# A change to a kernel

A Trainium2 kernel in Tile. Each change is traced through the code before it is run; then its result is given, and at the end why.

## The inputs

From the reference program:

~~~python
D_MODEL = 1024
BATCH = 1
SEQ = 256
DEPTH = 2
PLE_DIM = 256
NSA_HEADS = 8
NSA_HEAD_DIM = 64
NSA_GROUPS = 2
NSA_Q_PER_GROUP = NSA_HEADS // NSA_GROUPS
CMP_BLOCK = 32
CMP_STRIDE = 16
CMP_HIDDEN = 4 * NSA_HEAD_DIM
SLC_BLOCK = 64
N_SELECT = 16
WINDOW = 512
Q_BLOCK = 128
RET_HEADS = 4
RET_HEAD_DIM = 128
RET_CHUNK = 128
ROPE_BASE = 10000.0
D_FF = 4 * D_MODEL
EPS = 1e-6
MASK_VALUE = -1e30
FORCE_SCORE = 1e4
NSA_Q_W = NSA_HEADS * NSA_HEAD_DIM
NSA_KV_W = NSA_GROUPS * NSA_HEAD_DIM
NSA_GATE_W = 3 * NSA_HEADS
RET_W = RET_HEADS * RET_HEAD_DIM
IN_SPLITS = (NSA_Q_W, NSA_KV_W, NSA_KV_W, NSA_KV_W, NSA_KV_W, NSA_KV_W, NSA_KV_W, NSA_GATE_W,
             RET_W, RET_W, RET_W, RET_W, D_MODEL, D_MODEL)
D_IN = sum(IN_SPLITS)
N_META = 16
BLOCK = 128
PAD = BLOCK - N_META
ROPE_THETA = 10000.0
NORM_EPS = 1e-6
MASK_VALUE_2 = -1e30
MLA_HEADS = 8
MLA_Q_LORA = 256
MLA_KV_LORA = 128
MLA_NOPE = 64
MLA_ROPE = 32
MLA_V = 64
MLA_QK = MLA_NOPE + MLA_ROPE
SB_HEADS = 8
def setup_inputs(seed=0):
    out = dict(first_inputs(seed))
    for name, value in second_inputs(seed + 1).items():
        if name != "x":
            out[name + "_2"] = value
    return out
def setup_inputs(seed=0):
    import zlib
    import numpy as np
    out = dict(_drawn_inputs(seed))
    spreads = {}
    factors = {'nsa_q_norm': 4.635,
     'nsa_k_norm': 4.069,
     'cmp_pos_k': 8.0,
     'cmp_pos_v': 3.13,
     'norm_ple': 3.335,
     'ln1_g_2': 6.541,
     'mla_cq_norm_g_2': 8.0,
     'mla_ckv_norm_g_2': 8.0,
     'mla_q_norm_g_2': 8.0,
     'mla_k_norm_g_2': 8.0,
     'diff_q_norm_g_2': 8.0,
     'diff_k_norm_g_2': 8.0,
     'diff_lambda_2': 8.0,
     'diff_out_norm_g_2': 8.0,
     'gate_b_2': 8.0,
     'ln2_g_2': 3.762}
    for name, (base, spread) in spreads.items():
        noise = np.random.default_rng([zlib.crc32(name.encode()), seed]).standard_normal(out[name].shape)
        drawn = base * np.exp(spread * noise) if base else spread * noise
        out[name] = __import__('jax').numpy.asarray(drawn.astype(out[name].dtype))
    for name, factor in factors.items():
        out[name] = (out[name] * factor).astype(out[name].dtype)
    return out
~~~

## The kernel

This version passes the check below. Parts that the changes do not touch are left out, as marked.

~~~python
import math
from contextlib import ExitStack, nullcontext
import numpy as np
import concourse.bass as bass
import concourse.tile as tile
from concourse import mybir
F32 = mybir.dt.float32
F32R = mybir.dt.float32r
AF = mybir.ActivationFunctionType
ALU = mybir.AluOpType
AX = mybir.AxisListType
PSUM = bass.MemoryType.PSUM
P = 128
D = 1024
S = 256
T2 = 272
NM = 16
EPS = 1e-6
NEG = -1e30
def constants():
    f = np.float32
    parts, where, at = [], {}, 0
# ... lines 23 to 49 left out
    sc = 128.0 ** -0.5
# ... lines 51 to 61 left out
    for nm, half, d in (("d", 32, 64), ("m", 16, 32)):
        iv = np.exp(f(-math.log(10000.0)) * (f(2.0) * np.arange(half, dtype=f) / f(d))).astype(f)
        a = (p2[:, None] * iv[None, :]).astype(f)
        for fn, g in (("cos", np.cos), ("sin", np.sin)):
# ... lines 66 to 86 left out
class Null:
    def __getattr__(self, n):
        return self
    def __call__(self, *a, **k):
        return self
    def __getitem__(self, i):
        return self
    def __enter__(self):
        return self
    def __exit__(self, *a):
        return False
# ... lines 98 to 119 left out
    for _ in gen:
# ... lines 121 to 125 left out
RAW, HILO = 3, 4
# ... lines 127 to 129 left out
class Kernel:
    def __init__(self, tc, A, C, out, ctx, plan=None, n1=0, dbg=None):
        self.dry = plan is None
        self.n1 = n1
        self.plan = [] if self.dry else plan
        self.A, self.out, self.dbg = A, out, dbg or {}
        self.tc, self.nc = tc, tc.nc
        self.wi = self.wdone_ = self.nsplit = self.ndma = 0
        self.raws, self.tiles = {}, {}
# ... lines 139 to 145 left out
        self.ps = pool("ps", 2, space=PSUM)
        self.cons = self.cp.tile([P, CONST.shape[1] - N1], F32, name="cons")
        self.ident = self.c("ident")
# ... lines 149 to 151 left out
    def c(self, name, rows=P):
        o, n = CAT[name]
        return self.cons1[:rows, o:o + n] if o < N1 else self.cons[:rows, o - N1:o - N1 + n]
    def acc(self, name="acc"):
        return self.ps.tile([P, 512], F32, name=name, tag="acc", bufs=4)
    def pt(self, name="pt"):
        return self.ps.tile([P, 512], F32, name=name, tag="t", bufs=2)
    def sx(self, name="sx"):
        return self.ps.tile([P, 512], F32, name=name, tag="s", bufs=2)
    def tt(self, out, a, b, op):
        self.nc.vector.tensor_tensor(out, a, b, op)
    def split(self, hi, lo, src, scale=None):
        nc = self.nc
        if scale is None:
            nc.scalar.copy(hi, src)
            return nc.vector.tensor_tensor(lo, src, hi.bitcast(F32), ALU.subtract)
        nc.scalar.mul(hi, src, scale)
        return nc.vector.scalar_tensor_tensor(lo, src, scale, hi.bitcast(F32), ALU.mult, ALU.subtract)
    def small(self, n, name="sm"):
        return self.hp.tile([P, 16], F32, name=name, tag="sm", bufs=24)[:, :n]
    def rsqrt(self, ss, p, n, mul, add, out=None):
        nc = self.nc
        v = self.small(n)[:p]
        r = self.small(n)[:p] if out is None else out
        nc.vector.tensor_scalar(v, ss, mul, add, ALU.mult, ALU.add)
        nc.gpsimd.tensor_tensor(r, v, self.half[:p, :n], ALU.pow)
        return r
    def act_tables(self, k):
        if self.dry:
            return Null()
        return self.nc.scalar.add_instruction(mybir.InstLoadActFuncSet(
            name=self.nc.get_next_instruction_name(), engine=mybir.EngineType.Activation, act_func_set_id=k, ins=[], outs=[]))
    def mm3(self, out, l, r, start, stop):
        mm = self.nc.tensor.matmul
        mm(out, l[0], r[0], start=start, stop=False)
        mm(out, l[0], r[1], start=False, stop=False)
        mm(out, l[1], r[0], start=False, stop=stop)
    def behind(self):
# ... lines 190 to 196 stand in the diff
        else:
            raw = self.wp.tile([P, 1024], F32, name="raw", tag="raw", bufs=RAW)
        self.nc.sync.dma_start(raw[:, :a * n].rearrange("p (a n) -> p a n", n=n), src)
        self.raws[j] = raw
# ... lines 201 to 208 stand in the diff
            lo = self.ap.tile([P, 1024], F32R, name="wlo", tag=f"wlox{e}")
        else:
            hi = self.wp.tile([P, 1024], F32R, name="whi", tag="whi", bufs=HILO)
            lo = self.wp.tile([P, 1024], F32R, name="wlo", tag="wlo", bufs=HILO)
        m = a * n
        self.last = self.split(hi[:, :m], lo[:, :m], raw[:, :m])
        v = lambda t: t[:, :m].rearrange("p (a n) -> p a n", n=n)
        self.tiles[j] = (v(hi), v(lo))
        self.nsplit += 1
    def ahead(self):
        return self.wdone_ + HILO - 1 + (XHILO if self.wdone_ + HILO + XHILO <= self.n1 else 0)
    def pump(self, upto):
        n = len(self.plan)
        while self.nsplit < min(upto, n):
            if self.ndma <= self.nsplit:
                self.wdma()
# ... lines 225 to 236 stand in the diff
    def wdone(self):
        self.wdone_ += 1
        if not self.dry:
            self.pump(self.ahead())
    def tick(self):
        if self.pend and self.pend[0][0] <= 0:
            self.pend.pop(0)[1]()
        self.pend = [(n - 1, f) for n, f in self.pend]
    def flush(self):
        while self.pend:
            self.pend.pop(0)[1]()
    def cols(self, name, i, c0, n, act, evict, lead=False, nk=8, bank=None):
        bank = bank or self.acc
        ps = [bank(), bank()]
        ld = lambda u: self.wload(lambda A: A[name][i][u * 256:(u + 1) * 256, c0:c0 + n].rearrange("(a p) n -> p a n", p=P), 2, n)
# ... lines 252 to 257 left out
        if lead:
            ws = []
            for u in range(nu):
                ws.append(ld(u))
                go(u, ws[u], 0)
# ... lines 263 to 266 left out
            for u in range(nu):
                go(u, ws[u], 1)
                self.wdone()
# ... lines 270 to 282 left out
        ps = {}
# ... lines 284 to 340 left out
    def gains(self, names):
# ... lines 342 to 344 left out
        at = 0
        for nm, w in names:
# ... lines 347 to 350 left out
        pt = self.pt()
        nc.tensor.transpose(pt[:, :n], rows[:n], self.ident[:n, :n])
        nc.vector.tensor_copy(g, pt[:, :n])
        at = 0
        for nm, w in names:
# ... lines 356 to 358 left out
    def put_T(self, src, t, c, dst, scale=None, raw=None):
        pt = self.pt() if t == 0 or raw is None else self.sx()
# ... lines 361 to 371 left out
    def gained(self, x, t, c, g, dst, raw=None):
# ... lines 373 to 387 left out
        for n, src, m in (("rh", "r", 0.5), ("ev", "v", EPS), ("ev64", "v", 64 * EPS), ("vp", "v", 1.0 / P)):
# ... lines 389 to 431 left out
    def heads_rstd(self, src, n, d, mul, add, out=None):
# ... lines 433 to 438 left out
    def block1(self, i, x, h, st, consts, before_gate, finish):
        nc, A, ap, sp = self.nc, self.A, self.ap, self.sp
        T = range(2)
        gq = sp.tile([P, 1], F32, name="gq", tag="gq")
        gk = sp.tile([P, 1], F32, name="gk", tag="gk")
        for t_, nm in ((gq, "nsa_q_norm"), (gk, "nsa_k_norm")):
# ... lines 445 to 447 left out
        for o, nm in ((0, "cmp_pos_k"), (1, "cmp_pos_v")):
# ... lines 449 to 452 left out
        for nm in "kv":
# ... lines 454 to 463 left out
        V = [ap.tile([P, 2, P], F32, name=f"vnsa{t}", tag=f"vnsa{t}") for t in T]
# ... lines 465 to 505 left out
        def ev_rg(t, ps):
            th = sp.tile([P, 512], F32, name="th", tag="A", bufs=2)
            nc.scalar.activation(th, ps, AF.Tanh, scale=st[t]["rh"])
# ... lines 509 to 511 left out
        def ev_m(a, c):
            def ev(t, ps):
# ... lines 514 to 516 left out
                nc.scalar.activation(d[:, c * 512:(c + 1) * 512], ps, AF.Tanh, scale=st[t]["rh"])
# ... lines 518 to 522 left out
        for t in T:
            for a, nm in enumerate(("rcos", "rsin")):
                nc.gpsimd.tensor_scalar(crt[t][:, a], self.c(nm)[:, t * 64:(t + 1) * 64], st[t]["r"], None, ALU.mult)
        fill1 = chain(cg(0, 512, ev_q), cg(1024, 280, ev_w))
        fill2 = chain(cg(1304, 512, rope_ev("q")), cg(1816, 512, rope_ev("k")), cg(2328, 512,
                      lambda t, ps: nc.scalar.mul(rv[t], ps, st[t]["r"])), cg(2840, 512, ev_rg))
        fill3 = chain(*[cg(3352 + D + c * 512, 512, ev_m(1, c)) for c in T])
        fill4 = chain(*[cg(3352 + c * 512, 512, ev_m(0, c)) for c in T])
        kvT = ap.tile([P, 4, S], F32, name="kvT", tag="kvT")
        qT = ap.tile([P, 4, S], F32, name="qT", tag="qT")
        kT = ap.tile([P, 2, 2, S], F32, name="kT", tag="kT")
        cm = {}
        def kv_prep():
            yield 2.0
            for t in T:
                pt = self.pt()
                for a in range(4):
                    nc.tensor.transpose(pt[:, a * P:(a + 1) * P], kvd[t][:, a].rearrange("p b d -> p (b d)"), self.ident)
# ... lines 541 to 548 stand in the diff
                    kv5 = kvT[pr, 2 * o:2 * o + 2].rearrange("p g (n j two) -> p g n j two", n=16, two=2)
                    for jh in range(2):
                        for gg in range(2):
                            nc.vector.tensor_tensor(
# ... lines 553 to 560 stand in the diff
            yield 3.0
            for t in T:
                pt = self.pt()
                for a in range(4):
                    nc.tensor.transpose(pt[:, a * P:(a + 1) * P], kn[t][:, a].rearrange("p b d -> p (b d)"), self.ident)
                nc.scalar.mul(kT[:, :, :, t * P:(t + 1) * P], pt.rearrange("p (b g n) -> p b g n", b=2, g=2), gk)
                pt = self.sx()
                for a in range(4):
                    nc.tensor.transpose(pt[:, a * P:(a + 1) * P], qn[t][:, a * P:(a + 1) * P], self.ident)
# ... lines 570 to 604 stand in the diff
            for o in range(2):
                for a in range(2):
                    nc.tensor.matmul(pc[:32, o * 64:(o + 1) * 64], yT[:, o, a * 32:(a + 1) * 32], w2s[o][:, a], start=a == 0, stop=a == 1)
            vc = sp.tile([32, 64], F32, name="vc", tag="vc", bufs=1)
            nc.scalar.copy(vc, pc[:32, 64:128])
            s = sp.tile([32, 64], F32, name="sqc", tag="sqc", bufs=1)
            ss = self.small(1)[:32]
            nc.scalar.activation(s, pc[:32, :64], AF.Square, accum_out=ss)
            r = self.rsqrt(ss, 32, 1, 1.0 / 64, EPS)
# ... lines 614 to 617 left out
            nc.tensor.transpose(pt[:, :32], kd.rearrange("p a d -> p (a d)"), self.ident[:32, :32])
# ... lines 619 to 621 left out
            for j in range(2):
                pr = slice(j * 64, j * 64 + 64)
                nc.scalar.mul(kcT[pr, :, j * 16:(j + 1) * 16], pt[pr, :32].rearrange("p (g n) -> p g n", g=2), gk[pr])
# ... lines 625 to 627 left out
            cm["kcT"], cm["vb"] = kcT, vb
            yield 2.6
            PcT = sp.tile([P, S], F32, name="PcT", tag="PcT", bufs=1)
            es = []
            for t in T:
                sx = self.sx()[:, :P]
                for hp in range(4):
                    nc.tensor.matmul(sx[:, hp * 32:(hp + 1) * 32], qT[:, hp, t * P:(t + 1) * P], kcT[:, hp // 2], start=True, stop=True)
                e = sp.tile([P, 8, 16], F32, name="ce", tag="ce")
                m = self.small(8)
                bc = lambda a: a.unsqueeze(2).to_broadcast([P, 8, 16])
                bh = lambda nm, n: self.c(nm)[:, t * 16:(t + 1) * 16].unsqueeze(1).to_broadcast([P, n, 16])
                self.tt(e, sx.rearrange("p (h n) -> p h n", h=8), bh("cadd", 8), ALU.add)
                self.tt(e, e, bc(rq[t]), ALU.mult)
                nc.vector.tensor_reduce(m, e, axis=AX.X, op=ALU.max)
# ... lines 643 to 646 left out
                s_ = self.small(8)
# ... lines 648 to 661 left out
        def retention():
# ... lines 663 to 676 left out
            for t in T:
                sx = self.sx()
# ... lines 679 to 690 left out
            ys = []
            for t in T:
                sx = self.sx()
# ... lines 694 to 696 left out
                src = sx.rearrange("p (h e) -> p h e", h=4)
                if t:
                    self.tt(y, px.rearrange("p (h e) -> p h e", h=4), self.c("xi").unsqueeze(2).to_broadcast([P, 4, P]), ALU.mult)
                    self.tt(y, y, src, ALU.add)
                    src = y
# ... lines 702 to 714 left out
        def nsa(ya):
            Ps, PTs, stt = {}, {}, {}
            def s_stage(c, t):
                g = c // 2
                K = P * (t + 1)
                sxs = [self.sx() for _ in range(2)]
                for j in range(2):
                    pr = slice(j * 64, j * 64 + 64)
# ... lines 723 to 730 left out
                s_ = self.small(16)
# ... lines 732 to 741 left out
                for j in range(2):
                    for br in range(2):
                        k = 2 * j + br
                        nc.scalar.activation(pe[j][:, br], pe[j][:, br], AF.Exp, bias=nm[:, k:k + 1], scale=rqc[:, j:j + 1],
                                             accum_out=sm[:, k:k + 1])
                Ps[c, t], stt[c, t] = pe, s_
            def n_stage(c):
                for t in T:
                    s_ = stt.pop((c, t))
# ... lines 751 to 762 left out
            def t_stage(c):
# ... lines 764 to 778 left out
                e1 = sp.tile([P, 4, P], F32, name="e1p", tag="e1p", bufs=2)
                nc.vector.tensor_copy(e1, p1.rearrange("p (b n) -> p b n", b=4))
                PTs[c] = (e0, e1)
            def v_stage(c):
                po = self.acc("po")
                e0, e1 = PTs.pop(c)
                g = c // 2
                gs = slice(g * 64, g * 64 + 64)
# ... lines 787 to 863 left out
        drain(self.ff("", i, h2, slice(0, S), ev2, sp))
# ... lines 865 to 874 left out
        ps = [self.acc("pa")[:wd[m], :n] for m in range(2)]
# ... lines 876 to 906 left out
    def col_sums(self, acc, tiles, mul, add, out=None):
        nc = self.nc
        pt = self.pt()
        n = len(tiles)
        v = self.small(4) if out is None else out
        for j, (q0, nq) in enumerate(tiles):
# ... lines 913 to 925 left out
        pt = self.pt()
        n = tiles[-1][0] + tiles[-1][1]
        f = tiles[0][0]
        for j, (q0, nq) in enumerate(tiles):
# ... lines 930 to 945 left out
        for k, fn in enumerate(("cos", "sin")):
# ... lines 947 to 959 left out
    def block2(self, i, xT, h, head, sqa, rows, last, h_next):
        nc, A, tc, hp, bp = self.nc, self.A, self.tc, self.hp, self.bp
        TL = [(0, 16), (16, 128), (144, 128)]
        QL = TL[1:] if last else TL
        f0 = QL[0][0]
        nq_ = T2 - f0
        QS = slice(f0, T2)
        OS = slice(0, nq_)
        x0 = 16 - f0
        mm = nc.tensor.matmul
# ... lines 970 to 988 left out
        with ExitStack() as cx:
# ... lines 990 to 1047 left out
            fl = {}
# ... lines 1049 to 1075 left out
            def natural_v(vT, name):
                V = [ap.tile([P, 512], F32, name=f"{name}{j}", tag=f"V{j}") for j in range(3)]
# ... lines 1078 to 1103 left out
            mqT = ap.tile([P, 8, T2], F32, name="mqT", tag="mqT")
            mkT = ap.tile([P, 8, T2], F32, name="mkT", tag="mkT")
            Vm = [ap.tile([P, 512], F32, name=f"Vm{j}", tag=f"V{j}") for j in range(3)]
            qsc = ap.tile([P, 2, 3, 8], F32, name="qsc", tag="qsc")
            vq_ = ap.tile([P, 4], F32, name="vq", tag="vq")
            def natural(fn, nkc, n, k0, evict, js):
                w = self.wload(fn, nkc, n)
                for j in js:
                    q0, nq = TL[j]
# ... lines 1113 to 1117 left out
            def mla_prep():
# ... lines 1119 to 1128 left out
                for j, (q0, nq) in enumerate(TL):
                    src = pt[:nq, j * 32:(j + 1) * 32]
# ... lines 1131 to 1149 left out
                def n1(w_):
# ... lines 1151 to 1156 left out
                    nc.vector.tensor_reduce(ss, sq, axis=AX.X, op=ALU.add)
                    if z_ == "k":
                        rs[w_] = self.rsqrt(ss, nq, 8, 1.0 / 96, krs[:nq, j:j + 1])
                    else:
                        self.rsqrt(ss, nq, 8, 1.0, vq[:nq, j:j + 1], qsc[:nq, 0, j])
                def n2(w_):
                    z_, j = work[w_]
                    nq = TL[j][1]
# ... lines 1165 to 1173 left out
                def n3(w_):
                    z_, j = work[w_]
                    q0, nq = TL[j]
                    z, dst, g = (k96[j][:nq], mkT, g96[:96, 1:2]) if z_ == "k" else (q96[j][:nq], mqT, g96[:96, 0:1])
                    for hh in range(2):
                        pt = self.pt()
                        for a in range(4):
                            nc.tensor.transpose(pt[:96, a * P:a * P + nq], z[:, hh * 4 + a], self.ident[:nq, :nq])
                        nc.scalar.mul(dst[:96, hh * 4:hh * 4 + 4, q0:q0 + nq], pt[:96].rearrange("p (a n) -> p a n", a=4)[:, :, :nq], g)
                nw = len(work)
                for s in range(nw + 2):
                    if s < nw:
                        n1(s)
                    if 1 <= s < nw + 1:
                        n2(s - 1)
                    if 2 <= s:
                        n3(s - 2)
                    if s == 0:
                        natural(uq(0, 512), 2, 512, 0, ev_q(0, 512), JQ)
                        natural(uq(512, 256), 2, 256, 0, ev_q(512, 256), JQ)
# ... lines 1194 to 1223 stand in the diff
                nc.vector.reciprocal(s_[:, 10:12], s_[:, 7:9])
            def tr_stage(pe, x):
                pt = self.pt()
                nc.tensor.transpose(pt[:, :P], pe[:, 16:144], self.ident)
                nc.tensor.transpose(pt[:, P:2 * P], pe[:, 176:304], self.ident)
                nc.tensor.transpose(pt[:, 2 * P:3 * P], pe[:, 304:432], self.ident)
                ea = sp.tile([P, 384], F32, name="ea", tag="ea", bufs=4)
                if x:
                    nc.scalar.copy(ea, pt[:, :384])
                else:
                    nc.vector.tensor_copy(ea, pt[:, :384])
                return ea
            def meta_T(PM, nh):
                pt = self.pt()
                aM = sp.tile([P, T2], F32, name="aM", tag="aM", bufs=1)[:nh * 16, :nq_]
                for j, (q0, nq) in enumerate(TL):
                    if isq(j):
                        nc.tensor.transpose(pt[:nh * 16, q0 - f0:q0 - f0 + nq], PM[j][:nq, :nh].rearrange("p h k -> p (h k)"), self.ident[:nq, :nq])
                nc.scalar.copy(aM, pt[:nh * 16, :nq_])
                return aM
            PARTS = [(j, o_, n_) for j, o_, n_ in ((0, 144, 0), (1, 0, 128), (2, 160, 256)) if isq(j)]
            oA = outT("oA")
            def mla_attn():
                PM = new_PM()
                oX = ap.tile([P, 4, S], F32, name="oX", tag="oX")
                vb = meta_v(Vm, 8, 64)
                E, EA = {}, {}
                for s in range(10):
                    if 1 <= s < 9:
                        hd = s - 1
                        pe, s_ = E[hd]
                        rc_stage(s_)
                        for j, o_, n_ in PARTS:
                            nq = TL[j][1]
                            r = s_[:nq, 9 + j:10 + j]
                            nc.gpsimd.tensor_scalar(PM[j][:nq, hd], pe[:nq, o_:o_ + 16], r, None, ALU.mult)
                            if n_:
# ... lines 1261 to 1279 stand in the diff
                    yield 2.8
                aM = meta_T(PM, 8)
                yield 2.8
                for c in range(4):
                    join(oA, vb, aM, oX, c)
            sq_ = ap.tile([P, 4, T2], F32, name="sbq", tag="cqh")
            sk_ = ap.tile([P, 4, T2], F32, name="sbk", tag="cql")
            vT = ap.tile([P, 4, T2], F32, name="vT", tag="cq")
            fill_sb = chain(*[win(416 + b * 256, ev_scaled(sq_, 2 * b, 0.125, ts=QS), ts=QS) for b in range(2)],
                            *[win(928 + b * 256, ev_scaled(sk_, 2 * b)) for b in range(2)],
                            *[win(1440 + b * 256, ev_scaled(vT, 2 * b, raw=True)) for b in range(2)])
            def sb_attn(oB):
                V = natural_v(vT, "Vs")
                vb = meta_v(V, 8, 64)
                oX = ap.tile([P, 4, S], F32, name="oX", tag="oX")
# ... lines 1295 to 1297 left out
                for c in range(4):
                    for hh in range(2):
                        pr = slice(hh * 64, hh * 64 + 64)
                        nc.gpsimd.tensor_copy(KB[pr, c, (2 * c + hh) * 16:(2 * c + hh + 1) * 16], sk_[pr, c, :NM])
                with tc.issue_after(fl["tanh"].ins):
                    ld = self.act_tables(LN_EXP)
                Y = self.acc("Y")[:, :nq_]
                sy = kbs[:, 512:512 + nq_]
                X, SA, SS = {}, {}, {}
                def soft(Z, a):
                    nc.scalar.activation(a, Z, AF.Abs)
# ... lines 1309 to 1340 stand in the diff
                        if f0 == 0:
# ... lines 1342 to 1370 stand in the diff
            dpre = {}
            def fill_diff():
                dpre["qk"] = pre = ap.tile([P, 8, T2], F32, name="dpre", tag="q96")
                dpre["v"] = dv = ap.tile([P, 4, T2], F32, name="dvT", tag="k96")
                for b in range(4):
                    ts = QS if b < 2 else slice(0, T2)
                    yield from win(1952 + b * 256, ev_scaled(pre, 2 * b, raw=True, ts=ts), ts=ts)
                for b in range(2):
                    yield from win(2976 + b * 256, ev_scaled(dv, 2 * b, raw=True))
            def diff_prep():
                pre = dpre["qk"]
                for nm, tg in (("k", "mkT"), ("q", "mqT")):
                    dT[nm] = ap.tile([P, 4, T2], F32, name="dT" + nm, tag=tg)
# ... lines 1384 to 1388 left out
                def n1(w_):
                    nm, j = work[w_]
                    q0, nq = TL[j]
                    o = 0 if nm == "q" else 4
                    pt = self.pt()
                    for a in range(4):
                        nc.tensor.transpose(pt[:nq, a * P:(a + 1) * P], pre[:, o + a, q0:q0 + nq], self.ident)
                    pv = pt[:nq].rearrange("p (n d) -> p n d", n=8)
                    sq = sp.tile([P, 8, 96], F32, name="sqm", tag="sqm", bufs=1)[:nq, :, :64]
                    nc.scalar.activation(sq, pv, AF.Square)
                    ss = self.small(8)[:nq]
                    nc.vector.tensor_reduce(ss, sq, axis=AX.X, op=ALU.add)
                    z = zs[w_] = sp.tile([P, 8, 64], F32, name="dz", tag="pe2", bufs=5)[:nq]
                    self.rope_gained(z.rearrange("p n (a d) -> p n a d", a=2), pv.rearrange("p n (a d) -> p n a d", a=2),
# ... lines 1403 to 1405 left out
                    else:
                        self.rsqrt(ss, nq, 8, 1.0, ve[:nq, 4 + j:5 + j], qsc[:nq, 1, j])
# ... lines 1408 to 1413 left out
                def n3(w_):
                    nm, j = work[w_]
                    q0, nq = TL[j]
                    z = zs.pop(w_)
                    pt = self.pt()
                    for a in range(4):
                        nc.tensor.transpose(pt[:, a * P:a * P + nq], z[:, 2 * a:2 * a + 2].rearrange("p n d -> p (n d)"), self.ident[:nq, :nq])
                    nc.scalar.copy(dT[nm][:, :, q0:q0 + nq], pt.rearrange("p (a n) -> p a n", a=4)[:, :, :nq])
                nw = len(work)
                for s in range(nw + 2):
                    if 2 <= s:
                        n3(s - 2)
                    if s < nw:
                        n1(s)
# ... lines 1428 to 1430 left out
            def diff_attn(before_tail):
                V = natural_v(dpre["v"], "Vd")
                vb = meta_v(V, 4, P)
                PM = new_PM()
                oN_ = ap.tile([P, 3, 4, P], F32, name="oN", tag="k96")
                E, EA = {}, {}
                for s in range(6):
                    if 1 <= s < 5:
                        hd = s - 1
                        (p1, s1), (p2, s2) = E[hd]
                        rc_stage(s1)
                        rc_stage(s2)
                        for j, o_, n_ in PARTS:
                            nq = TL[j][1]
                            r1, r2 = s1[:nq, 9 + j:10 + j], s2[:nq, 9 + j:10 + j]
                            v2 = p2[:nq, o_:o_ + 16 + n_]
                            nc.vector.tensor_scalar(v2, v2, r2, nlam[:nq], ALU.mult, ALU.mult)
                            nc.vector.scalar_tensor_tensor(PM[j][:nq, hd], p1[:nq, o_:o_ + 16], r1, p2[:nq, o_:o_ + 16], ALU.mult, ALU.add)
                            if n_:
# ... lines 1450 to 1459 stand in the diff
                        po = self.acc("po")
                        hs = slice(hd * P, (hd + 1) * P)
                        mm(po[:, :P], ea[:, :P], V[1][:, hs], start=True, stop=True)
                        mm(po[:, P:S], ea[:, P:2 * P], V[1][:, hs], start=True, stop=False)
                        mm(po[:, P:S], ea[:, 2 * P:], V[2][:, hs], start=False, stop=True)
                        nc.scalar.copy(oN_[:, 1:, hd], po[:, :S].rearrange("p (a n) -> p a n", a=2))
                    if 1 <= s < 5:
                        yield 1.0 if i == 0 else 0.85
                        EA[s - 1] = tr_stage(E.pop(s - 1)[0][0], s % 2)
                    yield 1.6 if i == 0 else 1.3
                aM = meta_T(PM, 4)
                yield 2.8
                before_tail()
                oC = fl["oC"] = outT("oC")
                rs = {}
                for j, (q0, nq) in enumerate(TL):
                    if not isq(j):
                        continue
                    pm = self.acc("pm")
                    mm(pm[:nq], aM[:, q0 - f0:q0 - f0 + nq], vb[:64], start=True, stop=True)
                    o = oN_[:nq, j]
                    pv = pm[:nq].rearrange("p (a b) -> p a b", a=4)
                    if j == 0:
                        nc.scalar.copy(o, pv)
                    else:
                        self.tt(o, pv, o, ALU.add)
                    sq = sp.tile([P, 768], F32, name="sqm", tag="sqm", bufs=1)[:nq, :512].rearrange("p (a b) -> p a b", a=4)
                    nc.scalar.activation(sq, o, AF.Square)
                    ss = self.small(4)[:nq]
                    nc.vector.tensor_reduce(ss, sq, axis=AX.X, op=ALU.add)
                    rs[j] = self.rsqrt(ss, nq, 4, 1.0 / P, EPS)
                yield 5.6
                for j, (q0, nq) in enumerate(TL):
# ... lines 1493 to 1515 left out
            def gate_b():
                fl["gB"] = [ap.tile([P, 4, T2], F32, name="gB", tag=f"oT{e}", bufs=2) for e in "hl"]
# ... lines 1518 to 1527 left out
            def gate_c():
                fl["gC"] = [ap.tile([P, 4, T2], F32, name="gC", tag=t) for t in ("cqh", "cql")]
# ... lines 1530 to 1535 left out
            drain(chain(*[branch(2, fl["oC"], gC, p2) for p2 in range(4)]))
# ... lines 1537 to 1598 left out
def program(K, C, stop=None):
    nc, A = K.nc, K.A
# ... lines 1601 to 1604 left out
    with ExitStack() as cx:
        K.ap = cx.enter_context(K.pool("ap", 1))
        K.sp = cx.enter_context(K.pool("sp", 2))
# ... lines 1608 to 1619 left out
        K.cons1 = K.ap.tile([P, N1], F32, name="cons1", tag="cons1")
# ... lines 1621 to 1627 left out
        for i in range(2):
# ... lines 1629 to 1660 left out
            def finish(t, c):
                if i:
                    raw = nx["xT"][:, c * 4:c * 4 + 4, 16 + t * P:16 + (t + 1) * P]
# ... lines 1664 to 1680 left out
        K.n1 = len(K.plan)
    with ExitStack() as cx:
        K.bp = cx.enter_context(K.pool("bp", 1))
# ... lines 1684 to 1689 left out
def body(tc, A, C, out, dbg=None, stop=None):
    with ExitStack() as ctx:
        dry = Kernel(Null(), A, Null(), Null(), ctx)
# ... lines 1693 to 1716 left out
~~~

## The check

Each version is built for the chip and then run in the instruction-level simulator with its race detector on. The run must end, and the outputs must be finite and agree with the reference within bounds. A version can fail by a data race, a semaphore race, a deadlock, NaN or inf, wrong values, a read of memory that it has not written, or a refusal by the build. The simulator fills memory that was never written with NaN and refuses most reads of bytes that still belong to an earlier tile. Tile gives a tile its slot at its first write; tiles of one tag take their slots in the order in which the code first writes them, while other ready work may be reordered; a deadlock over slots is found when the kernel is built.

## Change 1, to the kernel above

~~~diff
--- before.py
+++ after.py
@@ -190,7 +190,7 @@
         return nullcontext() if self.dry else self.tc.issue_after(self.last.ins)
     def wdma(self):
         j = self.ndma
-        src, a, n = self.plan[j]
+        src, a, n, _ = self.plan[j]
         e = j % (RAW + XRAW) - RAW
         if e >= 0 and j < self.n1:
             raw = self.ap.tile([P, 1024], F32, name="raw", tag=f"rawx{e}")
@@ -201,8 +201,12 @@
         self.ndma += 1
     def wsplit(self):
         j = self.nsplit
-        _, a, n = self.plan[j]
+        _, a, n, whole = self.plan[j]
         raw = self.raws.pop(j)
+        if whole:
+            self.tiles[j] = raw[:, :a * n].rearrange("p (a n) -> p a n", n=n)
+            self.nsplit += 1
+            return
         e = j % (HILO + XHILO) - HILO
         if e >= 0 and j < self.n1:
             hi = self.ap.tile([P, 1024], F32R, name="whi", tag=f"whix{e}")
@@ -225,12 +229,12 @@
             self.wsplit()
             while self.ndma < min(self.nsplit + RAW + (XRAW if self.ndma < self.n1 else 0), n):
                 self.wdma()
-    def wload(self, fn, a, n):
+    def wload(self, fn, a, n, whole=False):
         if self.dry:
-            self.plan.append((fn(self.A), a, n))
-            return Null(), Null()
+            self.plan.append((fn(self.A), a, n, whole))
+            return (Null(), Null()) if not whole else Null()
         j = self.wi
-        assert self.plan[j][1:] == (a, n), (j, self.plan[j][1:], a, n)
+        assert self.plan[j][1:] == (a, n, whole), (j, self.plan[j][1:], a, n)
         self.wi += 1
         self.pump(max(j + 1, self.ahead()))
         return self.tiles.pop(j)
@@ -541,8 +545,7 @@
                 nc.scalar.copy(kvT[:, :, t * P:(t + 1) * P], pt.rearrange("p (a n) -> p a n", a=4))
             zz = []
             for o in range(2):
-                zb = sp.tile([P, 16, 2, 16], F32, name="zb", tag="B", bufs=2)
-                z2 = ap.tile([P, 16, 2, 32], F32R, name="z2", tag=f"z2{o}")
+                zb = ap.tile([P, 16, 2, 16], F32, name="zb", tag=f"z2{o}")
                 nc.gpsimd.memset(zb[:, :, :, 15:16], 0.0)
                 for hf in range(2):
                     pr = slice(hf * 64, hf * 64 + 64)
@@ -553,8 +556,7 @@
                                 zb[pr, jh * 8:jh * 8 + 8, gg, 0:15].rearrange("p j n -> p n j"),
                                 kv5[:, gg, jh:jh + 15, :, hf],
                                 posT[pr, o, jh * 8:jh * 8 + 8].unsqueeze(1).to_broadcast([64, 15, 8]), ALU.add)
-                self.split(z2[:, :, 0], z2[:, :, 1], zb.rearrange("p j g n -> p j (g n)"))
-                zz.append(z2.rearrange("p j e n -> p j (e n)"))
+                zz.append(zb.rearrange("p j g n -> p j (g n)"))
                 yield 2.6
             cm["zz"] = zz
         def qk_prep():
@@ -570,35 +572,34 @@
                 nc.scalar.mul(qT[:, :, t * P:(t + 1) * P], pt.rearrange("p (a n) -> p a n", a=4), gq)
                 yield 2.6
         def compress():
-            ys = []
-            for o, nm in ((0, "k"), (1, "v")):
-                z2 = cm["zz"][o]
-                ps = self.acc()[:64, :256]
-                for u in range(4):
-                    w = self.wload(lambda A: A["cmp_w1_" + nm][i][u * 512:(u + 1) * 512].rearrange("(a p) n -> p a n", p=P), 4, 256)
-                    for a in range(4):
-                        j = u * 4 + a
-                        nc.tensor.matmul(ps, z2[:, j], w[0][:, a], start=j == 0, stop=False, skip_group_check=True)
-                        nc.tensor.matmul(ps[:32], z2[:, j, :32], w[1][:, a], start=False, stop=j == 15, skip_group_check=True)
-                    self.wdone()
-                    yield 1.5
-                u = sp.tile([32, 256], F32, name="gu", tag="e1", bufs=3)
-                y = sp.tile([32, 256], F32, name="gy", tag="e1", bufs=3)
-                s = sp.tile([32, 256], F32, name="gs", tag="e1", bufs=3)
-                nc.scalar.copy(s, ps[32:])
-                self.tt(s, s, ps[:32], ALU.add)
-                nc.scalar.activation(u, s, AF.Square)
-                nc.vector.tensor_scalar(u, u, 0.044715, 1.0, ALU.mult, ALU.add)
-                self.tt(u, u, s, ALU.mult)
-                nc.scalar.activation(u, u, AF.Tanh, scale=math.sqrt(2.0 / math.pi))
-                nc.vector.scalar_tensor_tensor(y, u, 1.0, s, ALU.add, ALU.mult)
-                ys.append(y)
+            ps = self.acc()[:, :256]
+            for u in range(4):
+                ws = [self.wload(lambda A: A["cmp_w1_" + nm][i][u * 512:(u + 1) * 512].rearrange("(a p) n -> p a n", p=P), 4, 256, True) for nm in "kv"]
+                for a in range(0, 4, 2):
+                    j = u * 4 + a
+                    for o in range(2):
+                        for e in range(2):
+                            nc.tensor.matmul(ps[o * 64 + e * 32:o * 64 + e * 32 + 32], cm["zz"][o][:, j + e] if not self.dry else Null(),
+                                             ws[o][:, a + e], start=j == 0, stop=j == 14, skip_group_check=True)
+                self.wdone()
+                self.wdone()
+                yield 2.4
+            u, y, s = (sp.tile([P, 256], F32, name="g" + n, tag="e1", bufs=3)[:96] for n in "uys")
+            for o in range(3):
+                nc.scalar.copy(s[o * 32:o * 32 + 32], ps[o * 32 + 32:o * 32 + 64])
+            self.tt(s, s, ps[:96], ALU.add)
+            nc.scalar.activation(u, s, AF.Square)
+            nc.vector.tensor_scalar(u, u, 0.044715, 1.0, ALU.mult, ALU.add)
+            self.tt(u, u, s, ALU.mult)
+            nc.scalar.activation(u, u, AF.Tanh, scale=math.sqrt(2.0 / math.pi))
+            nc.vector.scalar_tensor_tensor(y, u, 1.0, s, ALU.add, ALU.mult)
             yield 5.2
             yT = sp.tile([P, 2, 64], F32, name="gyT", tag="gyT", bufs=1)
             pt = self.pt()
             for o in range(2):
                 for a in range(2):
-                    nc.tensor.transpose(pt[:, o * 64 + a * 32:o * 64 + (a + 1) * 32], ys[o][:, a * P:(a + 1) * P], self.ident[:32, :32])
+                    nc.tensor.transpose(pt[:, o * 64 + a * 32:o * 64 + (a + 1) * 32], y[o * 64:o * 64 + 32, a * P:(a + 1) * P],
+                                        self.ident[o * 64:o * 64 + 32, o * 64:o * 64 + 32])
             nc.scalar.mul(yT.rearrange("p a b -> p (a b)"), pt[:, :P], 0.5)
             yield 2.6
             pc = self.pt()
@@ -1194,30 +1195,41 @@
                     yield 3.6
             def new_PM():
                 return [sp.tile([P, 8, 16], F32, name=f"PM{j}", tag=f"PM{j}", bufs=1) for j in range(3)]
-            def sc_stage(q, k, z, m):
-                ps = self.sx()
-                pe = sp.tile([P, 512], F32, name="pe", tag="pe2", bufs=5)
-                s_ = self.small(12)
+            def sc_stage(maps, z):
                 at = {0: 144, 1: 0, 2: 160}
                 js = [j for j in range(3) if isq(j)]
+                pss = [self.sx() for _ in maps]
                 for j in js[-2:] + js[:-2]:
                     q0, nq = TL[j]
-                    mm(ps[:nq, at[j]:at[j] + q0 + nq], q[:, q0:q0 + nq], k[:, :q0 + nq], start=True, stop=True)
-                for j in js:
-                    q0, nq = TL[j]
-                    K = q0 + nq
-                    nc.vector.tensor_tensor_reduce(
-                        out=pe[:nq, at[j]:at[j] + K], in0=ps[:nq, at[j]:at[j] + K], in1=self.c("maskz")[:nq, 144 - q0:144 - q0 + K],
-                        scale=1.0, scalar=-3.0e38, op0=ALU.add, op1=ALU.max, accum_out=s_[:nq, j:j + 1])
-                sc = qsc[:, z, :, m]
-                if f0 == 0:
-                    nc.vector.scalar_tensor_tensor(s_[:NM, 3:4], s_[:NM, 0:1], -1.0, sc[:NM, 0:1], ALU.mult, ALU.mult)
-                nc.vector.scalar_tensor_tensor(s_[:, 4:6], s_[:, 1:3], -1.0, sc[:, 1:3], ALU.mult, ALU.mult)
-                for j in js:
-                    q0, nq = TL[j]
-                    v = pe[:nq, at[j]:at[j] + q0 + nq]
-                    nc.scalar.activation(v, v, AF.Exp, bias=s_[:nq, 3 + j:4 + j], scale=sc[:nq, j:j + 1], accum_out=s_[:nq, 6 + j:7 + j])
-                return pe, s_
+                    for ps, (q, k, m) in zip(pss, maps):
+                        mm(ps[:nq, at[j]:at[j] + q0 + nq], q[:, q0:q0 + nq], k[:, :q0 + nq], start=True, stop=True)
+                out = []
+                for ps, (q, k, m) in zip(pss, maps):
+                    pe = sp.tile([P, 512], F32, name="pe", tag="pe2", bufs=5)
+                    s_ = self.small(12)
+                    for j in js:
+                        q0, nq = TL[j]
+                        K = q0 + nq
+                        nc.vector.tensor_tensor_reduce(
+                            out=pe[:nq, at[j]:at[j] + K], in0=ps[:nq, at[j]:at[j] + K], in1=self.c("maskz")[:nq, 144 - q0:144 - q0 + K],
+                            scale=1.0, scalar=-3.0e38, op0=ALU.add, op1=ALU.max, accum_out=s_[:nq, j:j + 1])
+                    sc = qsc[:, z, :, m]
+                    if f0 == 0:
+                        nc.vector.scalar_tensor_tensor(s_[:NM, 3:4], s_[:NM, 0:1], -1.0, sc[:NM, 0:1], ALU.mult, ALU.mult)
+                    nc.vector.scalar_tensor_tensor(s_[:, 4:6], s_[:, 1:3], -1.0, sc[:, 1:3], ALU.mult, ALU.mult)
+                    for j in js:
+                        q0, nq = TL[j]
+                        v = pe[:nq, at[j]:at[j] + q0 + nq]
+                        nc.scalar.activation(v, v, AF.Exp, bias=s_[:nq, 3 + j:4 + j], scale=sc[:nq, j:j + 1], accum_out=s_[:nq, 6 + j:7 + j])
+                    out.append((pe, s_))
+                return out
+            def pv_pair(V, c, ea, oX):
+                po = self.acc("po")
+                for k0, k1, n0 in ((0, 256, 0), (256, 384, P)):
+                    for x in range(2):
+                        vs = slice((2 * c + x) * 64, (2 * c + x + 1) * 64)
+                        mm(po[x * 64:x * 64 + 64, n0:S], V[1 if n0 == 0 else 2][:, vs], ea[x][:, k0:k1], start=n0 == 0, stop=n0 > 0, skip_group_check=True)
+                nc.scalar.copy(oX[:, c], po[:, :S])
             def rc_stage(s_):
                 if f0 == 0:
                     nc.vector.reciprocal(s_[:NM, 9:10], s_[:NM, 6:7])
@@ -1261,19 +1273,11 @@
                                 v = pe[:nq, o_ + 16:o_ + 16 + n_]
                                 nc.vector.tensor_scalar(v, v, r, None, ALU.mult)
                     if s < 8:
-                        E[s] = sc_stage(mqT[:96, s], mkT[:96, s], 0, s)
+                        E[s] = sc_stage([(mqT[:96, s], mkT[:96, s], s)], 0)[0]
                     if 2 <= s:
                         hd = s - 2
-                        c, hh = hd // 2, hd % 2
-                        if hh == 0:
-                            po = self.acc("po")
-                        ea = EA.pop(hd)
-                        pr = slice(hh * 64, hh * 64 + 64)
-                        vs = slice(hd * 64, hd * 64 + 64)
-                        mm(po[pr, :S], Vm[1][:, vs], ea[:, :256], start=True, stop=False, skip_group_check=True)
-                        mm(po[pr, P:S], Vm[2][:, vs], ea[:, 256:], start=False, stop=True, skip_group_check=True)
-                        if hh:
-                            nc.scalar.copy(oX[:, c], po[:, :S])
+                        if hd % 2:
+                            pv_pair(Vm, hd // 2, [EA.pop(hd - 1), EA.pop(hd)], oX)
                     if 1 <= s < 9:
                         yield 1.4
                         EA[s - 1] = tr_stage(E.pop(s - 1)[0], s % 2)
@@ -1309,32 +1313,20 @@
                     with tc.issue_after(ld.ins):
                         nc.scalar.activation(a, a, AF.Exp, scale=-1.0)
                         nc.scalar.activation(a, a, AF.Ln, bias=1.0)
-                def pv(hd):
-                    c, hh = hd // 2, hd % 2
-                    pr = slice(hh * 64, hh * 64 + 64)
-                    vs = slice(hd * 64, hd * 64 + 64)
-                    if hh == 0:
-                        X["po"] = self.acc("po")
-                    po = X["po"]
-                    ex = SA.pop(hd)
-                    mm(po[pr, :S], V[1][:, vs], ex[:, :256], start=True, stop=False, skip_group_check=True)
-                    mm(po[pr, P:S], V[2][:, vs], ex[:, 256:], start=False, stop=True, skip_group_check=True)
-                    if hh:
-                        nc.scalar.copy(oX[:, c], po[:, :S])
                 yield 1.4
-                for s in range(10):
-                    if s < 8:
-                        c, hh = s // 2, s % 2
-                        pr = slice(hh * 64, hh * 64 + 64)
-                        x_ = X[s] = self.sx("X")[:, :384]
-                        mm(x_[:, :256], sk_[pr, c, 16:144], sq_[pr, c, 16:272], start=True, stop=False, skip_group_check=True)
-                        mm(x_[:, 256:], sk_[pr, c, 144:272], sq_[pr, c, 144:272], start=False, stop=False, skip_group_check=True)
-                        for b in (0, 256):
-                            self.tt(x_[:, b:b + P], x_[:, b:b + P], self.c("smask"), ALU.add)
-                        a = sp.tile([P, 512], F32, name="sa", tag="pe2", bufs=5)[:, :384]
-                        soft(x_, a)
-                        nc.vector.scalar_tensor_tensor(a, x_, 0.0, a, ALU.max, ALU.add)
-                        SA[s] = a
+                for s in range(5):
+                    if s < 4:
+                        xs = X[s] = [self.sx("X")[:, :384] for _ in range(2)]
+                        for k0, n0, n1 in ((16, 0, 256), (144, 256, 384)):
+                            for x in range(2):
+                                pr = slice(x * 64, x * 64 + 64)
+                                mm(xs[x][:, n0:n1], sk_[pr, s, k0:k0 + P], sq_[pr, s, k0:272], start=n0 == 0, stop=False, skip_group_check=True)
+                        SA[s] = [sp.tile([P, 512], F32, name="sa", tag="pe2", bufs=5)[:, :384] for _ in range(2)]
+                        for x_, a in zip(xs, SA[s]):
+                            for b in (0, 256):
+                                self.tt(x_[:, b:b + P], x_[:, b:b + P], self.c("smask"), ALU.add)
+                            soft(x_, a)
+                            nc.vector.scalar_tensor_tensor(a, x_, 0.0, a, ALU.max, ALU.add)
                     if s == 0:
                         for c in range(4):
                             mm(Y, KB[:, c], sq_[:, c, QS], start=c == 0, stop=False, skip_group_check=True)
@@ -1342,29 +1334,28 @@
                             self.tt(Y[:, :NM], Y[:, :NM], self.c("smeta"), ALU.add)
                         soft(Y, sy)
                         nc.vector.scalar_tensor_tensor(sy, Y, 0.0, sy, ALU.max, ALU.add)
-                    yield 4.2 if s == 0 else 1.4
-                    if 1 <= s < 9:
-                        hd = s - 1
-                        x_, a = X.pop(hd), SA[hd]
-                        mm(x_, self.c("ntri"), a, start=False, stop=False, skip_group_check=True)
-                        mm(x_[:, 128:256], self.c("nall"), a[:, 256:], start=False, stop=True, skip_group_check=True)
-                        if hd == 0:
+                    if 1 <= s:
+                        for x, (a, _) in enumerate(SS[s - 1]):
+                            hd = 2 * s - 2 + x
+                            nh = self.c("nallh")[:, 112 - 16 * hd:240 - 16 * hd]
+                            mm(Y[:, x0:], nh, a[:, :256], start=False, stop=hd == 7, skip_group_check=True)
+                        if s == 4:
+                            aM = sp.tile([P, T2], F32, name="aM", tag="aM", bufs=1)[:, :nq_]
+                            fl["exp"] = nc.scalar.activation(aM, Y, AF.Exp)
+                        pv_pair(V, s - 1, [ex for _, ex in SS.pop(s - 1)], oX)
+                    yield 6.4 if s < 4 else 2.8
+                    if s < 4:
+                        SS[s] = []
+                        for x_, a in zip(X.pop(s), SA.pop(s)):
+                            mm(x_, self.c("ntri"), a, start=False, stop=False, skip_group_check=True)
+                            mm(x_[:, 128:256], self.c("nall"), a[:, 256:], start=False, stop=True, skip_group_check=True)
+                            ex = sp.tile([P, 384], F32, name="ex", tag="ea", bufs=4)
+                            nc.scalar.activation(ex, x_, AF.Exp)
+                            self.tt(a[:, 128:256], a[:, 128:256], a[:, 256:], ALU.add)
+                            SS[s].append((a, ex))
+                        if s == 0:
                             mm(Y, self.c("bdtri"), sy, start=False, stop=False, skip_group_check=True)
-                        self.tt(a[:, 128:256], a[:, 128:256], a[:, 256:], ALU.add)
-                        SS[hd] = a
-                        ex = sp.tile([P, 384], F32, name="ex", tag="ea", bufs=4)
-                        nc.scalar.activation(ex, x_, AF.Exp)
-                        SA[hd] = ex
-                    if 2 <= s:
-                        hd = s - 2
-                        nh = self.c("nallh")[:, 112 - 16 * hd:240 - 16 * hd]
-                        mm(Y[:, x0:], nh, SS.pop(hd)[:, :256], start=False, stop=hd == 7, skip_group_check=True)
-                    if s == 9:
-                        aM = sp.tile([P, T2], F32, name="aM", tag="aM", bufs=1)[:, :nq_]
-                        fl["exp"] = nc.scalar.activation(aM, Y, AF.Exp)
-                    if 2 <= s:
-                        pv(s - 2)
-                    yield 2.8
+                        yield 2.6
                 for c in range(4):
                     join(oB, vb, aM, oX, c)
             dT = {}
@@ -1450,10 +1441,8 @@
                                 v1 = p1[:nq, o_ + 16:o_ + 16 + n_]
                                 nc.vector.scalar_tensor_tensor(v1, v1, r1, p2[:nq, o_ + 16:o_ + 16 + n_], ALU.mult, ALU.add)
                     if s < 4:
-                        E[s] = []
-                        for x in range(2):
-                            E[s].append(sc_stage(dT["q"][x * 64:x * 64 + 64, s], dT["k"][x * 64:x * 64 + 64, s], 1, 2 * s + x))
-                            yield 0.7 if i == 0 else 0.55
+                        E[s] = sc_stage([(dT["q"][x * 64:x * 64 + 64, s], dT["k"][x * 64:x * 64 + 64, s], 2 * s + x) for x in range(2)], 1)
+                        yield 1.4 if i == 0 else 1.1
                     if 2 <= s:
                         hd = s - 2
                         ea = EA.pop(hd)
~~~

### Trace

1. Hunks in order.
- `wdma`, `wsplit`, `wload`: the plan gains a `whole` flag; a whole tile skips the hi/lo split and is handed out as the fp32 `raw` tile (tags `raw`, `rawx{e}`).
- `kv_prep`: `zb` moves to `ap`, tag `z2{o}`, fp32 [P,16,2,16]; the split and `z2` go.
- `compress`: one `acc` bank, four 32-partition groups; two whole weights per trip; three shifted ScalarE copies; GELU on 96 partitions; transposes from partitions 0 and 64 into one `pt`.
- `sc_stage`: takes a list of maps, one `sx` bank each; `pv_pair` is new, one `po` bank.
- `mla_attn`: PV every second head; two `ea` tiles held.
- `sb_attn`: heads in pairs, 5 trips; tags `s`, `pe2`, `ea`, `acc`.
- `diff_attn`: one `sc_stage` call with two maps.

2. Raw slots. Can a held whole tile block a later DMA? With no extra slots, `wload` of j runs `pump(j + HILO - 1)`, so tiles to j+2 are passed on and DMAs are traced to `nsplit + RAW`, that is j+5. RAW = 3, so DMA j+3 needs a free `raw` slot, and that of raw j now frees only after matmuls traced later. Tile gives a slot at first write, so the DMA waits until one is free; the matmuls on j and j+1 need two raw tiles, both earlier in tag order, so the eight whole tiles drain in pairs. A cycle needs a traced split whose raw waits on j while a `compress` matmul waits on something behind that split. The splits block their own consumers and, by tag order, later splits, and other ready work may be reordered. `XRAW`, `XHILO` and the interleaving of `compress` with the fillers are left out, so this is not followed further.

3. `zb`. `memset(zb[:, :, :, 15:16], 0.0)` covers n = 15; the adds cover hf 0..1 (128 partitions), j 0..15, gg 0..1, n 0..14. All 512 words per partition are written under `zb` before the first matmul. The tile is 2 KiB against 4 KiB for `z2`, so space shrinks. `zz[o][:, j + e]` is [128, 32], fp32, and the weights are fp32 too.

4. `compress` accumulation. Trip u=0: j = 0, 2; u=3: j = 12, 14. Group (o, e) writes partitions o·64+e·32..+32, that is 0, 32, 64, 96, and sums chunks j+e: e=0 the even ones, e=1 the odd ones up to 15. Do four `start=j == 0` clear each other? The Trainium skill, PSUM — Partial Sum Buffer, states that a first matmul clears bits only over the quadrants it writes, and that groups in different quadrants are independent. Each group has one start and one stop (j == 14). All have K = 128 from partition 0, so they are column tiles of one row tile.

5. Evacuation. o=0: s[0:32] ← ps[32:64]; o=1: s[32:64] ← ps[64:96]; o=2: s[64:96] ← ps[96:128]. `self.tt(s, s, ps[:96], ALU.add)` gives s[0:32] = k even + k odd, s[64:96] = v even + v odd, and s[32:64] a finite mix that no transpose reads. One SBUF and one PSUM input, both from partition 0. Three tiles u, y, s fill `e1` with bufs=3; `s` is written first, then `u`, then `y`, and none waits on another's release. The values agree with the old sum.

6. Transposes in `compress`. The new line is `nc.tensor.transpose(pt[:, o * 64 + a * 32:...], y[o * 64:o * 64 + 32, a * P:(a + 1) * P], self.ident[o * 64:o * 64 + 32, o * 64:o * 64 + 32])`. For o=0 both operands start at partition 0 with K = 32: row tile 0, columns 0..63 of `pt`. For o=1 both start at partition 64 with K = 32: row tile 64, columns 64..127 of the same `pt`, all 128 output partitions. The Trainium skill, TensorE: Matmul & The Clock Gate, states that a transpose is a matmul, that the row of the tile position is the operands' start partition, and that small-K matmuls in distinct row groups run at the same time. Is there anything between (o=0, a=1) and (o=1, a=0)? The loop holds four transposes back to back. Both read the one tile `y`, complete after a single `scalar_tensor_tensor`, so no wait falls between them. They write disjoint columns of the one `pt`, and Tile gives two TensorE instructions queue order only. The Trainium skill, PSUM — Partial Sum Buffer, states that different row tiles may not access one bank at the same time, that software must order them, and that two such writes into one bank and quadrant raise the collision. Queue order fixes start and end order, not exclusion. Before the change both `ys[o]` sat at partition 0 with `self.ident[:32, :32]`, one row tile. This is a PSUM bank conflict, present in both layers, first at i = 0 of block 1.

7. `sc_stage`. In `diff_attn` the maps use partitions 0..63 and 64..127, different row tiles, but `pss` gives each its own `sx` tile, and `s` has bufs=2. Columns: j=1 0..143, j=0 144..159, j=2 160..431; each matmul has start and stop. `pe2`: at trip s, p1 of s-1 is held until `tr_stage`, p2 of s-1 is last read before the new call, two new ones are written: at most 4 of 5.

8. `pv_pair`. Order: x=0 and x=1 with start on columns 0..255, then both without start on 128..255. x=0 writes quadrants 0-1, x=1 quadrants 2-3, so the second start leaves the first group's bits. K = 128 from partition 0 in all four. In `mla_attn`, s=3 uses heads 0 and 1, made at s=1 and s=2; s=9 uses 6 and 7, made at s=7 and s=8. At most two `ea` tiles are held in its own sequence, of 4; what runs beside it is left out.

9. `sb_attn`. Trip 0: xs[0] from rows 0..63, xs[1] from rows 64..127, separate banks. The start clears the bank's bits; columns 256..383 then overwrite and set theirs; the masks are added by VectorE; `ntri` accumulates on 0..383. The `Exp` after the yield frees both banks before trip s+1 allocates. `pe2`: two held in `SS[s - 1]` plus two new is 4 of 5, and the readers of the held pair do not depend on the new pair. `Y`: KB matmuls at s=0, `bdtri` at the end of s=0, `nallh` for hd = 0,1 at s=1 up to 6,7 at s=4, then `Exp`. The `nallh` matmuls follow the add into `a[:, 128:256]`, which follows the `ntri` read. `ex`: two live. `Y` and one `po` use 2 of 4 `acc` slots. The order matches the old code.

10. Weighing. Steps 3, 4, 5, 7, 8 and 9 close on printed lines. Step 2 leaves a possible slot deadlock that would be met at build, but no cycle can be formed from the printed lines. Step 6 is an unordered pair of TensorE writes from row tiles 0 and 64 into one bank, independent of schedule. The forecast is a data race as a PSUM bank conflict on `pt` in `compress`, with a slot deadlock on `raw` the less likely alternative.

Verdict before the run: it fails with a data race (chance of passing: 30 in 100).

### Result

The version failed with a data race.

~~~text
PsumBankConflict: PSUM bank conflict (core 0): PE WRITE(pt_836) and the earlier PE WRITE(pt_836) both use PSUM bank 0, partitions 0-31, and nothing orders them: the earlier instruction is PE instruction #328 and engine PE is only synchronized with PE instructions through #290. PSUM collision: two Tensor Engine matmuls from different row tiles (stationary operands at SBUF partitions 0 and 64, tiling mode 32x128) write the same PSUM bank quadrant (partitions 0-127 and 0-127) without ordering. The PE array runs different row tiles of one tiling mode concurrently; on trn2 this is NRT error 1004 (PSUM_COLLISION) at 4 or more fp32 columns per matmul and silently wrong sums at 1-2 columns.
Prior Instruction I-838 :  PE Matmult out=[dt.float32@pt_836_set+32:[[512, 128], [1, 32]]] in=[dt.float32@cons_67_set:[[1720, 32], [1, 32]], dt.float32@gy_776_set+128:[[256, 32], [1, 128]]] start_tensor_calc=True stop_tensor_calc=True is_transpose=True tile_size=(32, 128) tile_position=(0, 0) 
Current Instruction I-839 :  PE Matmult out=[dt.float32@pt_836_set+64:[[512, 128], [1, 32]]] in=[dt.float32@cons_67_set+110144:[[1720, 32], [1, 32]], dt.float32@gy_776_set+16384:[[256, 32], [1, 128]]] start_tensor_calc=True stop_tensor_calc=True is_transpose=True tile_size=(32, 128) tile_position=(64, 0) 
~~~

## Trying a fix

Step 6 of the trace found this fault: pt_836 is the tile `pt` of `compress`, I-838 the transpose of o=0, a=1 from partition 0 and I-839 that of o=1, a=0 from partition 64. The repair transposes all 96 partitions of `y` at once, so only one row tile remains.

~~~diff
--- before.py
+++ after.py
@@ -597,9 +597,8 @@
             yT = sp.tile([P, 2, 64], F32, name="gyT", tag="gyT", bufs=1)
             pt = self.pt()
-            for o in range(2):
-                for a in range(2):
-                    nc.tensor.transpose(pt[:, o * 64 + a * 32:o * 64 + (a + 1) * 32], y[o * 64:o * 64 + 32, a * P:(a + 1) * P],
-                                        self.ident[o * 64:o * 64 + 32, o * 64:o * 64 + 32])
-            nc.scalar.mul(yT.rearrange("p a b -> p (a b)"), pt[:, :P], 0.5)
+            for a in range(2):
+                nc.tensor.transpose(pt[:, a * P:a * P + 96], y[:, a * P:(a + 1) * P], self.ident[:96, :96])
+            nc.scalar.mul(yT.rearrange("p o (a n) -> p a o n", a=2),
+                          pt[:, :2 * P].rearrange("p (a o n) -> p a o n", a=2, o=2)[:, :, :, :32], 0.5)
             yield 2.6
             pc = self.pt()
~~~

Both transposes start at partition 0 with K = 96, so they share a row tile and queue order suffices. Partitions 32 to 63 of `y` hold finite values. The copy reads columns 0-31 and 64-95 of each 128-column block, all written, and restores the old layout of `yT`. No new slot is taken. Risks are the four-dimensional access pattern and a later fault, in the paired stages or the accuracy, that the stop at instruction #328 hid. Chance of passing: 82 in 100.

The patched version passed the check.

The run confirms that with both transposes at partition 0 the reported conflict is gone and the outputs stay within bounds; the patched version was not run on a chip. This cures the fault with no added wait. It gives up the possible overlap of row tiles 0 and 64 and transposes the unused rows 32 to 63 of `y` too. The message gives #328 as the number of the earlier transpose, I-838; the failed run stopped at the later one, I-839. The printed lines show no second place to mend. Hunks that no run tested alone are not proven one by one.

## Why change 1 failed

The rule that decides the case is that different row tiles of one tiling mode may not write one PSUM bank and quadrant at once, disjoint columns included, and that software must order them; it stands in the message and in step 6. The old loop also shared one `pt`, protected because both `ys[o]` and their identity slice started at partition 0. A chip would be harmed: 32 fp32 columns per transpose is above the count at which the message reports error 1004 (not run).

The trace in hindsight. Step 6 decided it: it named the pair that the message reports. One clause of step 2 is false as stated: `wload` pumps to `max(j + 1, self.ahead())` and `ahead` counts from `wdone_`, so `pump(j + HILO - 1)` fits only the first load of a pair; the second follows with no `wdone` between and has the same target. Step 2 also rested on left-out lines (`XRAW`, `XHILO`, the interleaving with the fillers) and counted the lookahead with no extra slots. The result settles its doubt: the kernel built and ran, and the patched version keeps the whole tiles on `raw`, so no slot deadlock exists there. Step 8 left out what runs beside `mla_attn`, and step 9 counted the slots of `sb_attn` alone, so step 10 goes too far where it says that these two steps close on printed lines. Step 6's "first at i = 0 of block 1" is likely but not named by the message. The patched version alters only the transposes and the `mul`, and its pass shows that the simulator met no fault in the parts that steps 3, 4, 5, 7, 8 and 9 cover.

To carry over. When a change moves matmul or transpose operands with fewer than 128 rows to a new start partition, or makes such operands share a PSUM tile, list the start partition of each TensorE write into a PSUM tile. Writes from different row tiles of one tiling mode into one bank and quadrant can collide even in disjoint columns, unless a wait for the earlier write or an explicit drain lies between them. Give each row tile its own PSUM tile, or start all the operands in one row tile.
